# A change to a kernel

A Trainium2 kernel in raw Bass. Each change is traced through the code before it is run; then its result is given, and at the end why.

## The inputs

From the reference program:

~~~python
D_MODEL = 1024
BATCH = 1
SEQ = 256
DEPTH = 1
ATTN_HEADS = 6
ATTN_HEAD_DIM = 64
ATTN_WIDTH = ATTN_HEADS * ATTN_HEAD_DIM
MOBA_BLOCK = 256
MOBA_TOPK = 3
MOBA_QUERY_CHUNK = 64
SSD_HEADS = 6
SSD_HEAD_DIM = 64
SSD_WIDTH = SSD_HEADS * SSD_HEAD_DIM
SSD_GROUPS = 2
SSD_STATE = 128
SSD_CONV = 4
SSD_CHUNK = 128
XBC_WIDTH = SSD_WIDTH + 2 * SSD_GROUPS * SSD_STATE
POOL_WINDOWS = (2, 4, 8, 16)
POOL_GROUPS = len(POOL_WINDOWS)
POOL_GROUP_DIM = 64
POOL_WIDTH = POOL_GROUPS * POOL_GROUP_DIM
MIX_WIDTH = ATTN_WIDTH + SSD_WIDTH + POOL_WIDTH
IN_PROJ_WIDTH = 3 * ATTN_WIDTH + SSD_WIDTH + XBC_WIDTH + SSD_HEADS + POOL_WIDTH
FFN_HIDDEN = ((8 * D_MODEL // 3 + 255) // 256) * 256
NORM_EPS = 1e-6
NEG_INF = -1e30
CTX_LEN = 256
GRID_W = 64
N_HEADS = 8
HEAD_DIM = 64
D_ATTN = N_HEADS * 2 * HEAD_DIM
D_HYENA = D_MODEL
SHORT_CONV = 3
FILTER_EMB = 33
FILTER_ORDER = 64
DECAY_TARGET = 1e-2
FAST_DECAY_PCT = 0.3
SLOW_DECAY_PCT = 1.5
D_FF = 2816
ROPE_THETA = 10000.0
def setup_inputs(seed=0):
    out = dict(first_inputs(seed))
    for name, value in second_inputs(seed + 1).items():
        if name != "x":
            out[name + "_2"] = value
    return out
def setup_inputs(seed=0):
    import zlib
    import numpy as np
    out = dict(_drawn_inputs(seed))
    spreads = {}
    factors = {'conv_b': 3.688,
     'b_ada_2': 3.528,
     'norm_g_2': 4.758,
     'hy_conv_b_2': 8.0,
     'filt_b1_2': 6.502,
     'filt_b2_2': 5.885,
     'filt_b3_2': 4.794,
     'filt_freq_2': 8.0,
     'lambda_k1_2': 8.0,
     'subln_g_2': 8.0}
    for name, (base, spread) in spreads.items():
        noise = np.random.default_rng([zlib.crc32(name.encode()), seed]).standard_normal(out[name].shape)
        drawn = base * np.exp(spread * noise) if base else spread * noise
        out[name] = jnp.asarray(drawn.astype(out[name].dtype))
    for name, factor in factors.items():
        out[name] = (out[name] * factor).astype(out[name].dtype)
    return out
~~~

## The kernel

This version passes the check below. Parts that the changes do not touch are left out, as marked.

~~~python
from contextlib import ExitStack
import numpy as np
import concourse.bass as bass
from concourse import mybir
F32 = mybir.dt.float32
F32R = mybir.dt.float32r
ALU = mybir.AluOpType
ACT = mybir.ActivationFunctionType
AX = mybir.AxisListType
P = 128
D = 1024
KD = D // P
# ... lines 13 to 20 stand in the diff
HEADS1 = 6
NT1 = 3
HEADS2 = 8
LAM_INIT = 0.2
DT1, XBC1, Z1, POOL1, QKV1 = 0, 1, 8, 11, 13
N_IN1 = 22
_WIDTHS = [("norm_mix", 8), ("norm_ffn", 8), ("norm_final", 8), ("conv_w", 28), ("conv_b", 7),
           ("d_skip", 3), ("ssd_norm", 3), ("pool_scale", 2), ("b_ada", 72), ("norm_g", 48),
           ("hy_w", 72), ("hy_b", 24), ("hy_bias", 8), ("filt_b", 3), ("filt_freq", 1),
           ("subln", 1), ("dt_bias", 1), ("a_log", 1), ("lam_q", 2), ("lam_k", 2),
           ("filt_w1", 64), ("filt_w2", 64), ("filt_w3", 128)]
COL, NPAR = {}, 0
for _n, _w in _WIDTHS:
    COL[_n] = NPAR
    NPAR += _w
CONSTS = [("ones", 128), ("ident", 128), ("tri", 128), ("mask384", 384), ("maskT", 128),
          ("eps", 1), ("eps_sq", 1), ("one", 1)]
CC, NCON = {}, 0
for _n, _w in CONSTS:
    CC[_n] = NCON
    NCON += _w
def constants():
    a = np.arange(P)
    c = np.zeros((P, NCON), np.float32)
    c[:, CC["ones"]:CC["ones"] + 128] = 1.0
    c[:, CC["ident"]:CC["ident"] + 128] = np.eye(P)
    c[:, CC["tri"]:CC["tri"] + 128] = a[:, None] <= a[None, :]
    causal = np.where(a[None, :] <= a[:, None], 0.0, NEG)
    c[:, CC["mask384"]:CC["mask384"] + 128] = causal
    c[:, CC["mask384"] + 256:CC["mask384"] + 384] = causal
    c[:, CC["maskT"]:CC["maskT"] + 128] = causal.T
    c[:, CC["eps"]] = EPS
    c[:, CC["eps_sq"]] = EPS * EPS
    c[:, CC["one"]] = 1.0
    t = np.arange(T)
    rcount = np.zeros((P, 2, T), np.float32)
    for g, w in enumerate((2, 4, 8, 16)):
        rcount[64 * (g % 2):64 * (g % 2) + 64, g // 2] = 1.0 / np.minimum(t + 1, w)
    p = np.arange(P)
    axis, half, i = p // 32 % 2, p // 16 % 2, p % 16
    inv = (np.float32(10000.0) ** (-(2 * i).astype(np.float32) / np.float32(32))).astype(np.float32)
    pos = np.where(axis[:, None] == 0, t[None, :] // 64, t[None, :] % 64).astype(np.float32)
    ang = (pos * inv[:, None]).astype(np.float32).astype(np.float64)
    rope = np.zeros((P, 2, T), np.float32)
    rope[:, 0] = np.cos(ang)
    rope[:, 1] = np.where(half[:, None] == 0, -np.sin(ang), np.sin(ang))
    th = np.pi * (2 * t[None, :] + 1) * t[:, None] / 512.0
    dft = np.zeros((P, 8, T), np.float32)
    dft[:, 0:2] = np.cos(th).reshape(2, P, T).transpose(1, 0, 2)
    dft[:, 2:4] = np.sin(th).reshape(2, P, T).transpose(1, 0, 2)
    dft[:, 4:6] = (np.cos(th).T / 256).reshape(2, P, T).transpose(1, 0, 2)
    dft[:, 6:8] = (np.sin(th).T / 256).reshape(2, P, T).transpose(1, 0, 2)
    bands = 16
    tl = np.linspace(0.0, 1.0, T, dtype=np.float32)[:, None]
    w = (2.0 * np.pi * t.astype(np.float32)[:, None] / T).astype(np.float32)
    f = np.linspace(1e-4, bands - 1, bands, dtype=np.float32)[None, :]
    z = np.concatenate([tl, np.cos(f * w), -np.sin(f * w)], axis=-1).astype(np.float32)
    zt = np.zeros((64, T), np.float32)
    zt[:33] = z.T
    deltas = np.linspace(np.log(1e-2) / 1.5, np.log(1e-2) / 0.3, D, dtype=np.float32)
    decay = (np.exp(-tl * np.abs(deltas)[None]).astype(np.float32)
             .reshape(2, P, 2, 512).transpose(2, 1, 0, 3))
    return dict(consts=c, rcount=rcount, rope=rope, dft=dft, filt_z=zt, decay=np.ascontiguousarray(decay))
IN2 = {"hy_x0": 0, "hy_x1": 8, "hy_v": 16, "q2": 24, "k2": 32, "v2": 40, "gate_hy": 48, "gate_da": 56}
N_BOTH, N_EARLY, N_ADA = 40, 16, 72
PARTS = (8, 8, 6)
TURNS = {
    "sq": dict(mix1=8, ffn1=8, pre2c=8, pre2x=16, post2=8, rows2=8, rows3=4),
    "acc": dict(mix1=6, ffn1=6, pre2c=7, pre2x=6, post2=6, rows2=4, rows3=2),
    "stat": dict(mix1=1, ffn1=1, pre2c=1, pre2x=1, post2=1),
    "root": dict(mix1=1, ffn1=1, pre2c=1, pre2x=2, post2=1, post2c=1, mod2x=1, mod2c=1, rows2=4, rows3=2),
    "rinv": dict(mix1=1, ffn1=1, pre2c=1, pre2x=1, final1=1, post2=1, mod2x=1, post2c=1, mod2c=1,
                 rows2=4, rows3=2),
    "xg": dict(ffn1=8, pre2c=8, pre2x=8, mod2x=8, rows2=4),
    "nh": dict(mix1=8, ffn1=8, pre2c=8, pre2x=8, mod2x=8, mod2c=8, pre3=6),
    "nl": dict(mix1=8, ffn1=8, pre2c=8, pre2x=8, mod2x=8, mod2c=8, pre3=6),
    "pr": dict(post2=8),
    "cq": dict(post2=8),
    "added": dict(post2=12),
    "x": dict(final1=8, post2x=8, rows2=4, rows3=4),
# ... lines 101 to 186 left out
def build(nc, d, out):
    st, work, ring = plan()
    with ExitStack() as ctx:
# ... lines 190 to 213 left out
        raw = keep("raw", [P, RAW, D])
        hi = keep("hi", [P, HL, D], F32R)
# ... lines 216 to 304 left out
        raw_landed = [sem(f"raw_landed{r}") for r in range(RAW)]
# ... lines 306 to 326 left out
        def _(sp):
# ... lines 328 to 331 left out
            for g, (kind, x) in enumerate(ring):
                r = g % RAW
                if g >= RAW:
                    was, y = ring[g - RAW]
# ... lines 336 to 432 left out
                gather_products(k)
            pool.wait_ge(slab_used, st["down2"][-1].s + 1)
            pool.dma_start(rope[:, :, :], d["rope"]).then_inc(sem("rope_landed"), 16)
            pool.wait_ge(sem("rinv"), since("rinv", "post2c") + 1)
            for k in range(KD):
                step(pool.tensor_tensor(proj[:, k, c_], proj[:, k, c_], rid[:, :], ALU.mult))
                step(pool.tensor_tensor(xT[:, k, c_], xT[:, k, c_], proj[:, k, c_], ALU.add))
                if k == 0:
                    pool.wait_ge(sem("rinv"), since("rinv", "mod2c") + 1)
                pool.tensor_tensor(xgd[:, k, :], xT[:, k, c_], ric2[:, :], ALU.mult).then_inc(sem("xg_mod2c"), 1)
            for x in st["hy_v"]:
                pool.wait_ge(bank_free[x.bank], x.use + 1)
                pool.tensor_tensor(u[:, x.j, :], u[:, x.j, :], cvt[:, x.j % 4, :], ALU.mult)\
                    .then_inc(sem("u_ready"), 1)
        @block.scalar
        def _(act):
            act.dma_start(par[:, :], d["params"]).then_inc(sem("par_landed"), 16)
            act.dma_start(con[:, :], d["consts"]).then_inc(sem("con_landed"), 16)
            def split(s):
                if s >= len(work):
                    return
                x = work[s]
                r, h, n = x.g % RAW, s % HL, x.kt * P
                act.wait_ge(raw_landed[r], 16 * (x.g // RAW) + 16)
                if s >= HL:
                    act.wait_ge(slab_used, s - HL + 1)
                act.activation(hi[:, h, 0:n], raw[:, r, 0:n], ACT.Copy).then_inc(hi_done, 1)
            def prime(n, func):
                act.activation(idle[:, n:n + 1], cc("one"), func).then_inc(sem("primed"), 1)
            def got(x):
                return ps[:, x.bank, 0:x.cols]
            def up(x):
                q, base = x.j // 2, PAIRS[x.name]
                if x.j % 2 == 0:
                    act.wait_ge(slab_used, x.s + 1)
                    if q >= 2:
                        act.wait_ge(sem("hl_done"), base + q - 1)
                    act.activation(sg[:, q % 2, 0:x.cols], got(x), ACT.Silu)\
                       .then_inc(bank_free[x.bank], 1)
                    split(x.s + HL)
                else:
                    split(x.s + HL)
                    act.wait_ge(bank_free[x.bank], x.use + 1)
                    act.activation(hidden(x, q, 0), gate_tile(x, q), ACT.Copy).then_inc(sem("hh_done"), 1)
            def feed(name):
                prime(1, ACT.Silu)
                for x in st[name]:
                    up(x)
            def rounded(m, src, k, cols, n=None):
                if m == "mod2c":
                    act.wait_ge(sem("xs_mod2c"), k + 1)
                else:
                    act.wait_ge(sem("xg"), since("xg", m) + (k if n is None else n) + 1)
                if m in ("ffn1", "mod2c"):
                    ins = act.activation(nh[:, k, cols], src[:, k, :], ACT.Copy)
                else:
                    ins = act.activation(nh[:, k, cols], src[:, k, :], ACT.Identity, bias=shift_of(m, k))
                ins.then_inc(sem("nh"), 1)
            def square(m, k, src, scale=1.0):
                if k >= 4:
                    if m in TURNS["acc"]:
                        act.wait_ge(sem("acc"), since("acc", m) + max(1, k - 4))
                    else:
                        act.wait_ge(sem("stat"), since("stat", m) + k - 3)
                act.activation(sq[:, k % 4, :], src, ACT.Square, scale=scale).then_inc(sem("sq"), 1)
            def root(m, to=None, src=None, bias="eps"):
                act.wait_ge(sem("stat"), since("stat", m) + TURNS["stat"][m])
                act.activation(rtmp[:, :] if to is None else to, ps[:, STAT, 0:T] if src is None else src,
                               ACT.Sqrt, scale=1.0 / D, bias=cc(bias)).then_inc(sem("root"), 1)
            act.wait_ge(sem("par_landed"), 16)
            for k in range(KD):
                if k % 4 == 0:
                    act.wait_ge(sem(f"x_landed{k // 4}"), 16)
                act.activation(nh[:, k, x_], xT[:, k, x_], ACT.Copy, scale=pc("norm_mix", k))\
                   .then_inc(sem("nh"), 1)
                if k == 3:
                    split(0)
            split(1)
            for k in range(4):
                square("mix1", k, xT[:, k, x_])
            split(2)
            for k in range(4, KD):
                square("mix1", k, xT[:, k, x_])
            act.wait_ge(sem("con_landed"), 16)
            prime(0, ACT.Sqrt)
            def exps(t):
                for qt, (a, b) in enumerate(((0, 128), (128, 384))):
                    act.wait_ge(sem("nmax_ready"), 2 * t + qt + 1)
                    for h in range(2):
                        o = 4 * t + 2 * qt + h
                        act.activation(prob[:, t % 2, h, a:b], prob[:, t % 2, h, a:b], ACT.Exp,
                                       bias=small[:, 2 + o:3 + o], accum_out=small[:, 14 + o:15 + o])\
                           .then_inc(sem("prob_ready"), 1)
            def v_tokens(t):
                act.wait_ge(sem("vt_ready"), t + 1)
                act.activation(vtok[:, :, t * P:t * P + P],
                               ps[:, 5, 0:256].rearrange("p (a n) -> p a n", a=2), ACT.Copy)\
                   .then_inc(sem("vtok_copied"), 1)
            def turned(t):
                act.wait_ge(sem("pt_ready"), t + 1)
                act.activation(pT[:, t % 2, :, :], ps[:, 6:8, 0:384], ACT.Copy).then_inc(sem("pt_copied"), 1)
            def mixed_heads(t):
                act.wait_ge(sem("o1_ready"), t + 1)
                act.activation(nh[:, t, c_], ps[:, STAT, 0:T], ACT.Copy).then_inc(sem("o1_hi"), 1)
            for x in st["in1"]:
                p = x.j
                split(x.s + HL)
                if p == 1:
                    root("mix1")
                    prime(1, ACT.Exp)
                if p == 2:
                    act.activation(small[0:6, 0:1], pc("a_log")[0:6, :], ACT.Exp).then_inc(sem("a_ready"), 1)
                    act.wait_ge(sem("dt_biased"), 1)
                    act.activation(dtA[0:6, 3, :], dtA[0:6, 2, :], ACT.Abs).then_inc(sem("dt_step"), 1)
                    act.wait_ge(sem("dt_step"), 1)
                    act.activation(dtA[0:6, 3, :], dtA[0:6, 3, :], ACT.Exp, scale=-1.0)\
                       .then_inc(sem("dt_step"), 1)
                    act.wait_ge(sem("dt_step"), 2)
                    act.activation(dtA[0:6, 3, :], dtA[0:6, 3, :], ACT.Ln, bias=cc("one")[0:6, :])\
                       .then_inc(sem("dt_step"), 1)
                if 1 <= p <= 7:
                    j = p - 1
                    act.wait_ge(sem("u1_done"), p + 1)
                    act.activation(cT[:, j, :], u1[:, XBC1 + j, :], ACT.Identity,
                                   scale=pc("conv_w", 21 + j), bias=pc("conv_b", j))\
                       .then_inc(sem("conv1_tap"), 1)
                if p == 6:
                    act.wait_ge(sem("lam_dots"), 1)
                    act.activation(small[:, 82:84], small[:, 82:84], ACT.Exp).then_inc(sem("lam_exp"), 1)
                if p == 7:
                    act.wait_ge(sem("dte_arg"), 1)
                    act.activation(small[:, 64:70], small[:, 64:70], ACT.Exp).then_inc(sem("dte_ready"), 1)
                    act.wait_ge(sem("dt_made"), 3)
                    act.activation(CE[:, 0:2, :], ps[:, 3, 256:512].rearrange("p (a n) -> p a n", a=2),
                                   ACT.Exp).then_inc(sem("ce_exp"), 1)
                    act.activation(CE[:, 2:6, :], ps[:, 6, :].rearrange("p (a n) -> p a n", a=4),
                                   ACT.Exp).then_inc(sem("ce_exp"), 1)
                if p == 9:
                    act.wait_ge(sem("conv1_done"), 7)
                    act.activation(cT[:, :, :], cT[:, :, :], ACT.Silu).then_inc(sem("cT_ready"), 1)
                if p == 10:
                    act.wait_ge(sem("c_landed"), 16)
                    act.activation(cvec[:, :, :], cvec[:, :, :], ACT.Silu).then_inc(sem("c_ready"), 1)
                    act.wait_ge(sem("u1_done"), Z1 + 3)
                    act.activation(u1[:, Z1:Z1 + 3, :], u1[:, Z1:Z1 + 3, :], ACT.Silu)\
                       .then_inc(sem("z_ready"), 1)
                    prime(2, ACT.Exp)
                if p == 11:
                    act.wait_ge(sem("ssd_made"), 2)
                    act.activation(btok[:, :, :], ps[:, STAT, 0:256].rearrange("p (g n) -> p g n", g=2),
                                   ACT.Copy).then_inc(sem("btok_copied"), 1)
                    act.wait_ge(sem("seg_ready"), 12)
                    act.activation(seg[:, :, :], seg[:, :, :], ACT.Exp).then_inc(sem("decay1_ready"), 1)
                if p == 13:
                    act.wait_ge(sem("ssd_made"), 4)
                    act.activation(prev[:, :], ps[:, 5, 0:384], ACT.Copy).then_inc(sem("prev_copied"), 1)
                if p == 15:
                    act.wait_ge(sem("gated_ready"), 1)
                    act.wait_ge(sem("ysq_zeroed"), 1)
                    act.activation(ysq[:, 0:4:3, :], yssd[:, 0:3:2, :], ACT.Square).then_inc(sem("ysq_ready"), 1)
                    for g in range(2):
                        rows = slice(64 * g, 64 * g + 64)
                        act.activation(ysq[rows, 1 + g, :], yssd[rows, 1, :], ACT.Square)\
                           .then_inc(sem("ysq_ready"), 1)
                if p in (15, 18):
                    exps((p - 15) // 3)
# ... lines 599 to 626 left out
            for x in st["out1"]:
                if x.j < KD - 1:
                    split(x.s + HL)
# ... lines 630 to 632 left out
            split(x.s + HL)
# ... lines 634 to 655 left out
            for x in st["down1"]:
                if x.j < 23:
                    split(x.s + HL)
# ... lines 659 to 675 left out
            split(st["down1"][-1].s + HL)
# ... lines 677 to 713 left out
            for x in st["down2"]:
                if x.last:
                    down_pair(x)
                split(x.s + HL)
# ... lines 718 to 748 left out
            for i, x in enumerate(st["mixed"]):
                split(x.s + HL)
# ... lines 751 to 761 left out
            for x in st["k2"]:
                split(x.s + HL)
                act.wait_ge(slab_used, x.s + 1)
                act.activation(kT[:, x.j, c_], ps[:, x.bank, c_], ACT.Copy).then_inc(sem("k_ctx_done"), 1)
            for x in st["v2"]:
                split(x.s + HL)
# ... lines 768 to 800 left out
            for name in WOVEN:
                for x in st[name]:
# ... lines 803 to 805 left out
                    split(x.s + HL)
# ... lines 807 to 848 left out
            for x in st["da_out"]:
                t_rounded(x.j)
                split(x.s + HL)
# ... lines 852 to 863 left out
            for x in st["o2"][:-2]:
                split(x.s + HL)
# ... lines 866 to 880 left out
            for n, (bank, k0, kn, tt) in enumerate(PIECES):
# ... lines 882 to 885 left out
                if n == 1:
                    split(st["o2"][-2].s + HL)
            split(st["o2"][-1].s + HL)
            feed("up3")
            prime(0, ACT.Sqrt)
            for x in st["down3"]:
                split(x.s + HL)
# ... lines 893 to 901 left out
        def _(dve):
# ... lines 903 to 910 left out
            def modulation(m, g):
                r = g % RAW
                dve.wait_ge(raw_landed[r], 16 * (g // RAW) + 16)
# ... lines 914 to 923 left out
            def split(s):
                if s >= len(work):
                    return
                x = work[s]
                for m, g in x.chunks:
                    modulation(m, g)
                r, h, w = x.g % RAW, s % HL, x.kt * P
                dve.wait_ge(hi_done, s + 1)
                dve.tensor_tensor(lo[:, h, 0:w], raw[:, r, 0:w], hi[:, h, 0:w].bitcast(F32),
                                  ALU.subtract).then_inc(lo_done, 1)
            def got(x):
                return ps[:, x.bank, 0:x.cols]
            def up(x):
                q, base = x.j // 2, PAIRS[x.name]
                if x.j % 2:
                    g = st[x.name][x.j - 1]
                    dve.wait_ge(bank_free[g.bank], g.use + 1)
                    dve.wait_ge(slab_used, x.s + 1)
                    dve.tensor_tensor(sg[:, q % 2, 0:x.cols], sg[:, q % 2, 0:x.cols], got(x), ALU.mult)\
                       .then_inc(bank_free[x.bank], 1)
                split(x.s + HL)
                if x.j % 2:
                    dve.wait_ge(sem("hh_done"), base + q + 1)
                    dve.tensor_tensor(hidden(x, q, 1), gate_tile(x, q), hidden(x, q, 0).bitcast(F32),
                                      ALU.subtract).then_inc(sem("hl_done"), 1)
            def reciprocal(m, to, src):
                dve.wait_ge(sem("root"), since("root", m) + 1)
                dve.reciprocal(to, src).then_inc(sem("rinv"), 1)
            def remainder(m, src, k, cols, n=None):
                dve.wait_ge(sem("nh"), since("nh", m) + (k if n is None else n) + 1)
                if m in ("ffn1", "mod2c"):
                    ins = dve.tensor_tensor(nl[:, k, cols], src[:, k, :], nh[:, k, cols].bitcast(F32),
                                            ALU.subtract)
                else:
                    ins = dve.scalar_tensor_tensor(nl[:, k, cols], src[:, k, :], shift_of(m, k),
                                                   nh[:, k, cols].bitcast(F32), ALU.add, ALU.subtract)
                ins.then_inc(sem("nl"), 1)
            def scaled(m, to, k, cols, gain, inv):
                dve.scalar_tensor_tensor(to[:, k, :], xT[:, k, cols], gain, inv, ALU.mult, ALU.mult)\
                   .then_inc(sem("xg"), 1)
            def operand(m, gain, at=None, between=None, inv=None, order=tuple(range(KD)), updated=None,
                        freed=None, ahead=None):
                dve.wait_ge(sem("rinv"), since("rinv", m) + 1)
                for n in range(KD + 2):
                    if n == at:
                        between()
                    if ahead:
                        ahead(n)
                    if n < KD:
                        if updated:
                            dve.wait_ge(sem("x"), since("x", updated) + order[n] + 1)
                        scaled(m, xg, order[n], x_, gain(order[n]), rinv[:, :] if inv is None else inv)
                    if n >= 2:
                        if freed:
                            freed(n - 2)
                        remainder(m, xg, order[n - 2], x_, n - 2)
            def updates(m):
                dve.wait_ge(sem("rinv"), since("rinv", "post2" if m == "post2x" else m) + 1)
                ks = []
                for k in range(KD + 1):
                    if k < KD:
                        ks.append(step(dve.tensor_tensor(proj[:, k, x_], proj[:, k, x_], rinv[:, :], ALU.mult)))
                    if k:
                        after(ks[k - 1])
                        dve.tensor_tensor(xT[:, k - 1, x_], xT[:, k - 1, x_], proj[:, k - 1, x_], ALU.add)\
                           .then_inc(sem("x"), 1)
                    yield
            def mean_square(to, t, inv, b, c, kept):
                after(step(dve.scalar_tensor_tensor(t, c, 1.0 / D, inv, ALU.mult, ALU.mult)))
                yield
                after(step(dve.scalar_tensor_tensor(t, b, 2.0 / D, t, ALU.mult, ALU.add)))
                yield
                after(step(dve.tensor_tensor(t, t, inv, ALU.mult)))
                yield
                dve.wait_ge(sem("ms"), kept)
                dve.tensor_tensor(to, t, to, ALU.add).then_inc(sem("ms"), 1)
            def gains(rows):
                for row, q, s, g, kind in rows:
                    k = step(dve.scalar_tensor_tensor(
                        gmod[:, row, :], mod[:, 8 * q:8 * q + 8, s], {"scale": 1.0, "half": 0.5, "gate": 1.0}[kind],
                        pc("norm_g", 8 * g, 8), ALU.add if kind == "scale" else ALU.mult, ALU.mult))
                return k
            step(dve.memset(small[:, :], 0.0))
            dve.wait_ge(sem("par_landed"), 16)
            for k in range(KD):
                if k % 4 == 0:
                    dve.wait_ge(sem(f"x_landed{k // 4}"), 16)
                dve.wait_ge(sem("nh"), since("nh", "mix1") + k + 1)
                dve.scalar_tensor_tensor(nl[:, k, x_], xT[:, k, x_], pc("norm_mix", k),
                                         nh[:, k, x_].bitcast(F32), ALU.mult, ALU.subtract)\
                   .then_inc(sem("nl"), 1)
                if k == 3:
                    split(0)
            split(1)
            split(2)
            k = step(dve.tensor_tensor(cols8[:, 0, :], pc("norm_final", 0, 8), pc("norm_final", 0, 8), ALU.mult))
            after(k)
            dve.tensor_scalar(cols8[:, 0, :], cols8[:, 0, :], EPS, None, ALU.add).then_inc(sem("gf_sq"), 1)
            after(1)
            dve.tensor_tensor(small[0:64, 80:82], pc("lam_q", 0, 2)[0:64, :], pc("lam_k", 0, 2)[0:64, :],
                              ALU.mult).then_inc(sem("lam_prod"), 1)
            step(dve.tensor_scalar(small[:, 84:85], pc("subln"), 1.0 - LAM_INIT, None, ALU.mult))
            def take_in(x):
                dve.wait_ge(slab_used, x.s + 1)
                dve.tensor_tensor(u1[:, x.j, :], got(x), rinv[:, :], ALU.mult).then_inc(sem("u1_done"), 1)
            def conv_taps(j):
                src = u1[:, XBC1 + j, :]
                dve.wait_ge(sem("conv1_tap"), j + 1)
                dve.wait_ge(sem("u1_done"), XBC1 + j + 1)
                for lag in (1, 2, 3):
                    ins = dve.scalar_tensor_tensor(cT[:, j, lag:T], src[:, 0:T - lag],
                                                   pc("conv_w", 7 * (3 - lag) + j), cT[:, j, lag:T],
                                                   ALU.mult, ALU.add)
                    if lag < 3:
                        after(step(ins))
                ins.then_inc(sem("conv1_done"), 1)
            def masked(t):
                dve.wait_ge(sem("scores_ready"), t + 1)
                dve.scalar_tensor_tensor(prob[:, t % 2, :, :], ps[:, 2:4, 0:384], 0.125,
                                         cc("mask384", 384).unsqueeze(1).broadcast_to([P, 2, 384]),
                                         ALU.mult, ALU.add).then_inc(sem("scores_masked"), 1)
                dve.wait_ge(sem("scores_masked"), t + 1)
                for qt, (a, b) in enumerate(((0, 128), (128, 384))):
                    o = 2 + 4 * t + 2 * qt
                    dve.tensor_reduce(small[:, o:o + 2], prob[:, t % 2, :, a:b], AX.X, ALU.max, negate=True)\
                       .then_inc(sem("nmax_ready"), 1)
            def normalized(t):
                dve.wait_ge(sem("prob_ready"), 4 * t + 4)
                o = 14 + 4 * t
                after(step(dve.reciprocal(small[:, o + 12:o + 16], small[:, o:o + 4])))
                for qt, (a, b) in enumerate(((0, 128), (128, 384))):
                    w = o + 12 + 2 * qt
                    dve.tensor_tensor(prob[:, t % 2, :, a:b], prob[:, t % 2, :, a:b],
                                      small[:, w:w + 2].unsqueeze(2).broadcast_to([P, 2, b - a]), ALU.mult)\
                       .then_inc(sem("prob_scaled"), 1)
            def head_remainder(t):
                dve.wait_ge(sem("o1_hi"), t + 1)
                dve.tensor_tensor(nl[:, t, c_], ps[:, STAT, 0:T], nh[:, t, c_].bitcast(F32), ALU.subtract)\
                   .then_inc(sem("o1_lo"), 1)
            def dtok(ch, kind):
                o = 160 + 12 * ch + 6 * kind
                return small[:, o:o + 6]
            def by_head(ap):
                return ap.rearrange("p (h d) -> p h d", h=6)
            def segments(j0, j1):
                for j in range(j0, j1):
                    ch, h = j // 6, j % 6
                    dve.scalar_tensor_tensor(seg[:, j, :], ps[:, (2, 3, 6)[j // 4], (j % 4) * P:(j % 4) * P + P],
                                             small[:, 40 + 6 * ch + h:41 + 6 * ch + h], cc("maskT", P),
                                             ALU.subtract, ALU.add).then_inc(sem("seg_ready"), 1)
            for x in st["in1"]:
                p = x.j
                if p >= 2:
                    take_in(x)
                if p == 5:
                    dve.wait_ge(sem("dt_made"), 1)
                    dve.tensor_copy(small[:, 82:84], ps[:, STAT, 60:62]).then_inc(sem("lam_dots"), 1)
                    dve.tensor_copy(small[:, 160:184], ps[:, STAT, 0:24]).then_inc(sem("dtok_copied"), 1)
                if p == 6:
                    dve.wait_ge(sem("dt_made"), 2)
                    k = step(dve.tensor_copy(small[:, 40:64], ps[:, STAT, 32:56]))
                    after(k)
                    dve.tensor_tensor(small[:, 64:70], small[:, 52:58], small[:, 40:46], ALU.subtract)\
                       .then_inc(sem("dte_arg"), 1)
                if p in (15, 18, 21):
                    masked((p - 15) // 3)
                split(x.s + HL)
                if p == 1:
                    reciprocal("mix1", rinv[:, :], rtmp[:, :])
                    dve.wait_ge(sem("rinv"), since("rinv", "mix1") + 1)
                    take_in(st["in1"][0])
                    take_in(x)
                    dve.wait_ge(sem("u1_done"), 1)
                    dve.tensor_scalar(dtA[0:6, 2, :], u1[0:6, DT1, :], pc("dt_bias")[0:6, :], None, ALU.add)\
                       .then_inc(sem("dt_biased"), 1)
                if p == 2:
                    dve.wait_ge(sem("dt_step"), 3)
                    dve.wait_ge(sem("dt_biased"), 1)
# ... lines 1102 to 1187 left out
            for x in st["out1"]:
# ... lines 1189 to 1191 left out
                if x.j < KD - 1:
                    split(x.s + HL)
            reciprocal("ffn1", rinv[:, :], rtmp[:, :])
            operand("ffn1", lambda k: pc("norm_ffn", k), 4, lambda: split(x.s + HL))
# ... lines 1196 to 1216 left out
            for x in st["down1"]:
# ... lines 1218 to 1221 left out
                split(x.s + HL)
# ... lines 1223 to 1290 left out
            for x in st["down2"]:
                split(x.s + HL)
# ... lines 1293 to 1351 left out
            for i, x in enumerate(st["mixed"]):
                split(x.s + HL)
# ... lines 1354 to 1369 left out
            for x in st["k2"]:
                split(x.s + HL)
# ... lines 1372 to 1374 left out
            for x in st["v2"]:
                split(x.s + HL)
# ... lines 1377 to 1448 left out
            for name in WOVEN:
                for x in st[name]:
# ... lines 1451 to 1464 left out
                    split(x.s + HL)
# ... lines 1466 to 1489 left out
            for x in st["da_out"]:
# ... lines 1491 to 1501 left out
                split(x.s + HL)
# ... lines 1503 to 1532 left out
            for x in st["o2"][:-2]:
                split(x.s + HL)
# ... lines 1535 to 1562 left out
            for x in st["o2"][-2:]:
                split(x.s + HL)
            for x in st["up3"]:
                up(x)
            for x in st["down3"]:
                split(x.s + HL)
# ... lines 1569 to 2183 left out
~~~

## The check

Each version is built for the chip and then run in the instruction-level simulator with its race detector on. The run must end, and the outputs must be finite and agree with the reference within bounds. A version can fail by a data race, a semaphore race, a deadlock, NaN or inf, wrong values, a read of memory that it has not written, or a refusal by the build. The simulator fills memory that was never written with NaN and refuses most reads of bytes that still belong to an earlier tile.

## Change 1, to the kernel above

~~~diff
--- before.py
+++ after.py
@@ -13,8 +13,8 @@
 T = 256
 FH = 2816
 KH = FH // P
-RAW = 5
-HL = 3
+RAW = 3
+HL = 4
 BANKS = 4
 EPS = 1e-6
 NEG = -1e30
~~~

### Trace

1. There is one hunk. `RAW = 5` becomes 3, which touches `raw` [P, RAW, D], the slots `g % RAW`, the semaphores `raw_landed[r]`, the SP wait on `ring[g - RAW]`, and the landing counts `16 * (x.g // RAW) + 16`. `HL = 3` becomes 4, which touches `hi` [P, HL, D] and the matching `lo`, the slots `s % HL`, the wait `slab_used >= s - HL + 1`, and every `split(x.s + HL)`.

2. Space. One slot of D = 1024 fp32 is 4096 bytes per partition. `raw` falls by 2 x 4096 = 8192. `hi` grows by 4096, and `lo`, indexed by the same h and width, grows by 4096 if it is sized like `hi`. The net is 0 bytes, so space is no concern. The operands keep their engines and dtypes.

3. Does every slab still get split? Before in1, ACT issues `split(0)` after k == 3, then `split(1)`, then `split(2)`. DVE issues the same three. These calls are literals and do not follow HL. The in1 loop then calls `split(x.s + HL)`. The three primed splits and the old `split(x.s + 3)` fit together when in1 starts at s = 0 with x.s = x.j. The old sequence is 0, 1, 2, 3, 4, and so on. The new one is 0, 1, 2, 4, 5, 6. Slab 3 is never split by either engine.

4. Counts on ACT. `hi_done` is 3 after the primed splits. `split(4)` at p = 0 waits for `slab_used >= 1`, writes hi slot 0 and makes the count 4. `split(5)` at p = 1 waits for `slab_used >= 2`, writes slot 1 and makes it 5. `split(6)` at p = 2 would make it 6. From here each split s leaves the count at s instead of s + 1.

5. Counts on DVE. `split(s)` has `dve.wait_ge(hi_done, s + 1)`. At p = 0, `split(4)` needs 5, which ACT reaches at its p = 1. At p = 1, `split(5)` needs 6, which only ACT `split(6)` at p = 2 supplies. Is ACT free to reach it?

6. ACT at p = 1, after `split(5)`, runs `root("mix1")` and `prime(1, ACT.Exp)`, then enters `if 1 <= p <= 7`, with `act.wait_ge(sem("u1_done"), p + 1)`, that is 2. DVE makes those increments only in `take_in`. For p = 0 and p = 1 they are skipped by `if p >= 2` and are made inside `if p == 1`, after `split(x.s + HL)`: `take_in(st["in1"][0])`, `take_in(x)`. DVE is stopped in `split(5)` ahead of them.

7. The cycle is closed. ACT waits for `u1_done >= 2` from DVE, while DVE waits for `hi_done >= 6` from ACT at p = 2. Both queues are strict FIFO, so neither can go around its wait. With HL = 3 the same place ran: DVE `split(4)` needed 5, and ACT `split(4)` at p = 1 was the fifth increment, before its `u1_done` wait. No timing changes this.

8. Does the smaller ring stop things sooner? If the first ring entries are weight slabs, g = 3, 4, 5 reuse slots 0, 1, 2 after slabs 0, 1, 2 are consumed, which the primed splits allow. The SP wait lines for the reuse and the ring order are left out, so an exact SP count cannot be formed. An earlier stall there would also be a hang.

9. A second fault follows from slab 3. Slot 3 % 4 = 3 of `hi` and `lo` is not written by splits 0, 1, 2, 4, 5 or 6; its first writer would be `split(7)`. If PE waits for `lo_done >= 4`, DVE `split(4)` meets that falsely and PE could read slot 3 unwritten before the whole core stops. The PE lines are left out, so its waits and work before slab 3 are not settled.

10. A third concern is raw slot 0. If it holds g = 3 and then g = 6, nobody waits for the g = 3 landing before the reuse. The Trainium skill's page on DMA bandwidth and descriptors says that only the completion semaphore orders two DMAs, so the two writes could overlap. The SP wait is left out, so this stays possible only.

11. Weighing. The ACT/DVE cycle at in1 p = 1 stands on printed lines and holds on every schedule. The unwritten slot 3 is the closest rival and may be reported first if PE reaches slab 3 and the read is refused at once. The DMA overlap ranks below both. The forecast is a hang in the first projection, with `hi_done` stuck at 5 and `u1_done` at 0.

Verdict before the run: it deadlocks (chance of passing: 2 in 100).

### Result

The version read memory that it had not written, or went out of bounds.

~~~text
RuntimeError: Attempt to read data for sbuf tensor hi (id: 18) accessed memory that's uninitialized
~~~

## Trying a fix

Step 9 found it: the tensor `hi` (id: 18) read while uninitialized fits slot 3, which splits 0, 1, 2, 4 and 5 never write. Both engines need `split(3)` before in1, after their `split(2)`; keeping the count at `HL` preserves the change and also removes step 7's cycle.

~~~diff
--- before.py
+++ after.py
@@ -511,5 +511,6 @@
             for k in range(4):
                 square("mix1", k, xT[:, k, x_])
-            split(2)
+            for s in range(2, HL):
+                split(s)
             for k in range(4, KD):
                 square("mix1", k, xT[:, k, x_])
@@ -1016,5 +1017,6 @@
                     split(0)
             split(1)
-            split(2)
+            for s in range(2, HL):
+                split(s)
             k = step(dve.tensor_tensor(cols8[:, 0, :], pc("norm_final", 0, 8), pc("norm_final", 0, 8), ALU.mult))
             after(k)
~~~

Splits now run 0, 1, 2, 3, then 4 at p = 0, so `hi_done` again equals s + 1 and slot 3 is written. If g = 3 is the fourth slab, its raw load needs only the earlier consumption of slot 0. The risk is later: modulation chunks come one slab earlier while the ring is two slots shorter, so a split may wait for a chunk that waits for `c_ready`, and that would deadlock. Chance of passing: 56 in 100.

The patched version passed the check.

The run confirms that slab 3's missing splits were the fault; it was not run on a chip. The patch cures it. The forecast's deadlock over modulation chunks and `c_ready` rested on left-out lines and did not appear. ACT's remaining opening squares now queue behind `split(3)` and its raw landing. The opening `split(0)` and `split(1)` stay literal, which would matter only for an `HL` below 2.

## Why change 1 failed

The deciding rule is the check's own: most reads of bytes that no instruction has written are refused, as this one of `hi` was. Before the change, the three literal opening splits filled exactly the three slots of `HL = 3`, and `split(x.s + HL)` went on from there without a gap.

A semaphore count says how many splits were made, not which. ACT's `split(4)` can raise `hi_done` to 4 while it fills slot 0, and DVE's `split(4)` does the same to `lo_done`. The reader is likely the TensorE product of slab 3, let through by such a count; its lines are left out.

A chip would be harmed too: if TensorE is let through by such a count, slab 3's product would use stale bytes, and ACT and DVE would block each other in any case, both queues being strict FIFO in the Trainium skill's TensorE page. Not run.

The trace in hindsight. Step 11 went wrong in its ranking. It put the hang first because the cycle "holds on every schedule", and kept the unwritten slot as the closest rival. That a cycle is certain does not say that it is reported first.

The printed code points the other way. The cycle holds two engines: ACT at `act.wait_ge(sem("u1_done"), p + 1)` and DVE at `dve.wait_ge(hi_done, s + 1)` with s = 5. `split(4)` and `split(5)` already need `slab_used` 1 and 2, so TensorE is running while the cycle forms. By then `hi_done` has passed 4 and DVE's `split(4)` can bring `lo_done` to 4. `BANKS = 4` suggests room for slabs 0 to 3 without a freed bank. A hang is final only when no engine can advance, whereas a bad read stops the run at once.

Steps 3 to 7 hold, but no run showed the cycle. The patched version does not have it: the extra ACT split makes `hi_done` 6 after `split(5)`. If g = 3 is slab 3, as step 10 supposes, its missing landing wait is made by ACT's added `split(3)`, and DVE's follows through `hi_done` 4.

To carry over. When a prefetch depth such as `HL` changes, check that the opening calls cover exactly slots 0 to HL - 1 before the loop's `x.s + HL` takes over. If one is missing, follow the engines outside any wait cycle to see whether a bad read comes before the hang.
